# A change to a kernel

A Trainium2 kernel in raw Bass. Each change is traced through the code before it is run; then its result is given, and at the end why.

## The inputs

From the reference program:

~~~python
D_MODEL = 2048
BATCH = 1
SEQ = 256
DEPTH = 1
DEC_BATCH = 8
DEC_SEQ = 8
PAST_LEN = 1024
PAGE_SIZE = 128
ATT_HEADS = 8
HEAD_DIM = 128
ATT_W = ATT_HEADS * HEAD_DIM
SSM_W = D_MODEL - ATT_W
SSM_GROUP = 16
SSM_GROUPS = SSM_W // SSM_GROUP
SSM_STATE = 64
D_FF = 5632
CONV_W = 3
Q_BLOCK = 128
N_MOD = 6
IN_COLS = 3 * ATT_W + SSM_W + 2 * D_MODEL
DN_ALPHA = (2.0 * DEPTH) ** 0.25
DN_BETA = (8.0 * DEPTH) ** -0.25
LN_EPS = 1e-5
SB_BIAS_LO = -7.0
SB_BIAS_HI = -5.0
kernel_name = 'stick_breaking_s5_hybrid_step'
~~~

The reference program's inputs, by name, type and shape:

~~~text
x_prompt: float32 [1, 256, 2048]
x_sample: float32 [8, 8, 2048]
cache_k: float32 [1, 80, 128, 8, 128]
cache_v: float32 [1, 80, 128, 8, 128]
state_ssm_re: float32 [1, 8, 64, 64]
state_ssm_im: float32 [1, 8, 64, 64]
state_conv: float32 [1, 8, 2, 11264]
page_table: int32 [8, 8]
c_prompt: float32 [1, 2048]
c_sample: float32 [8, 2048]
w_ada: float32 [1, 2048, 12288]
b_ada: float32 [1, 12288]
w_in: float32 [1, 2048, 8192]
w_att_br: float32 [1, 1024, 2048]
w_ssm_br: float32 [1, 1024, 2048]
w_out: float32 [1, 2048, 2048]
sb_bias: float32 [1, 8]
ssm_a_re: float32 [1, 64, 64]
ssm_a_im: float32 [1, 64, 64]
ssm_log_dt: float32 [1, 64]
ssm_b_re: float32 [1, 64, 64, 16]
ssm_b_im: float32 [1, 64, 64, 16]
ssm_c_re: float32 [1, 64, 16, 64]
ssm_c_im: float32 [1, 64, 16, 64]
ssm_d: float32 [1, 1024]
w_glu: float32 [1, 1024, 1024]
b_glu: float32 [1, 1024]
ln1_g: float32 [1, 2048]
ln1_b: float32 [1, 2048]
w_up: float32 [1, 2048, 11264]
conv_w: float32 [1, 3, 11264]
conv_b: float32 [1, 11264]
w_down: float32 [1, 5632, 2048]
ln2_g: float32 [1, 2048]
ln2_b: float32 [1, 2048]
~~~

## The kernel

This version passes the check below. Parts that the changes do not touch are left out, as marked.

~~~python
import math
import concourse.bass as bass
from concourse import mybir
P = 128
F32 = mybir.dt.float32
F32R = mybir.dt.float32r
I32 = mybir.dt.int32
ALU = mybir.AluOpType
ACT = mybir.ActivationFunctionType
ds = bass.ds
D = 2048
NP = 256
SB, ST = 8, 8
T = NP + SB * ST
HEADS, HD = 8, 128
AW = HEADS * HD
SW = D - AW
GROUPS, GC, GS = 64, 16, 64
FF = 5632
PAGE, PAGES = 128, 8
KD = D // P
KA = AW // P
# ... lines 23 to 26 left out
CP = NP // CHUNK
# ... lines 28 to 32 left out
SCALE = HD ** -0.5
EXT = 2 + NP + SB * (2 + ST)
QUARTERS = [12, 12, 10, 10]
TWO_PI = (6.28125, 0.0019350051879882812, 2.0 * math.pi - 6.28125 - 0.0019350051879882812)
ROUND = 1.5 * 2.0 ** 23
PI_IN = 3.1415925
# ... lines 39 to 45 stand in the diff
    def begin(self, index, per_pass, first=0):
        self.index, self.per_pass, self.k, self.first = index, per_pass, 0, first
    def end(self, passes):
        assert self.k == self.per_pass, (self.k, self.per_pass)
        self.count, self.index = self.count + passes * self.per_pass, None
    def mark(self, instruction):
        instruction.then_inc(self.sem, 1)
        if self.index is None:
            self.count += 1
        else:
            self.k += 1
    def settle(self):
        at = self.count if self.index is None else self.index * self.per_pass + (self.count - self.first * self.per_pass + self.k)
        self.eng.wait_ge(self.sem, at)
    def step(self, instruction):
        self.mark(instruction)
        self.settle()
def hybrid_step(nc, x_prompt, x_sample, cache_k, cache_v, state_ssm_re, state_ssm_im, state_conv, page_table,
# ... lines 64 to 69 left out
    S = {}
    def sem(name):
        S[name] = nc.alloc_semaphore(name)
        return S[name]
    base = (nc.sbuf_base + 127) // 128 * 128
    def at(name, shape, offset, dtype=F32):
        return nc.alloc_sbuf_tensor_at(name, shape, dtype, offset=base + offset)
    CH = T * 4
    small, r_x, r_h = 0, 16384, 16384 + KD * CH
    r_ring = r_h + 2 * KD * CH
    r_split = r_ring + RING * KD * P * 4
    r_u = r_split + 4 * KD * P * 4
    r_q, r_k, r_v = r_u + KA * CH, r_u + 2 * KA * CH, r_u + 3 * KA * CH
    r_vtok = r_v + KA * CH
    r_attl = r_vtok + 3 * AW * 4
    r_tail = r_attl + KA * CH
# ... lines 86 to 88 left out
    ident = at("ident", [P, P], small + 5568)
    mean_of = at("mean_of", [P, P], small + 6080)
    later = at("later", [P, P], small + 6592)
    ones = at("ones", [P, P], small + 7104)
    r_small2 = small + 7616
    masks = at("masks", [P, 384], small + 13312)
    lam8 = at("lam8", [P, 3, GROUPS], small + 14848)
    bias_h = at("bias_h", [P, HEADS], small + 15616)
    sign = at("sign", [P, 2], small + 15648)
    pages = at("pages", [1, SB * PAGES], small + 15680, I32)
    mask_new = at("mask_new", [ST, HEADS * ST], small + 15936)
    xT = at("xT", [P, KD, T], r_x)
    hH, hL = (at(n, [P, KD, T], r_h + i * KD * CH, F32R) for i, n in enumerate(("hH", "hL")))
    ring = [at(f"ring{i}", [P, KD, P], r_ring + i * KD * P * 4) for i in range(RING)]
    wH = [at(f"wH{i}", [P, KD, P], r_split + 2 * i * KD * P * 4, F32R) for i in range(2)]
    wL = [at(f"wL{i}", [P, KD, P], r_split + (2 * i + 1) * KD * P * 4, F32R) for i in range(2)]
    wH.append(at("wH2", [P, KD, P], r_vtok, F32R))
    wL.append(at("wL2", [P, KD, P], r_vtok + KD * P * 4, F32R))
    projT = at("projT", [P, 4 * KA, T], r_u)
# ... lines 108 to 112 left out
    zeros = at("zeros", [112, AW], r_u + 8704 + 24576 + 512)
    r_tail2 = r_vtok + 16384
# ... lines 115 to 122 left out
    cHL = at("cHL", [P, KD, 2 * NC], r_small2, F32R)
    ada_rows = at("ada_rows", [2 * NC, BLOCK], r_small2 + 1152)
    add_up = at("add_up", [2 * NC, NC], r_small2 + 3200)
    pows = [at(f"pow{n}", [P, GROUPS, CHUNK + 1], r_u + i * 2304) for i, n in enumerate(("R", "I"))]
    revs = [at(f"rev{n}", [P, GROUPS, CHUNK], r_u + 4608 + i * 2048) for i, n in enumerate(("R", "I"))]
    b1, b2, c1, c2 = (at(n, [P, GROUPS, GC], r_vtok + i * 4096) for i, n in enumerate(("b1", "b2", "c1", "c2")))
    bb1, bb2, bt = (at(n, [P, GROUPS, GC], r_h + 24576 + i * 4096) for i, n in enumerate(("bb1", "bb2", "bt")))
    V, VT, PT, PX, P_, w1s = (at(n, [P, GB, P], r_u + 8704 + i * 4096)
                              for i, n in enumerate(("V", "VT", "PT", "PX", "Pm", "w1s")))
    o_s = at("o_s", [P, P], r_u + 8704 + 6 * 4096)
# ... lines 133 to 146 stand in the diff
    U = at("U", [P, GROUPS, CT], r_q)
    G = at("G", [P, 2, GROUPS, CT], r_ring)
    Z = at("Z", [P, 2, GROUPS, CT + 1], r_ring + 20480)
# ... lines 150 to 160 left out
    h0 = at("h0", [P, 2, GROUPS, SB], r_vtok)
    t1 = at("t1", [P, 2, GROUPS], r_vtok + 4096)
    t2 = at("t2", [P, 2, GROUPS], r_vtok + 4096 + 512)
    u1 = at("u1", [P, GROUPS, SB], r_vtok + 5120)
    zf = at("zf", [P, GROUPS, SB], r_vtok + 7168)
    fin = at("fin", [GROUPS, NC, P], r_small2)
    ytk = at("ytk", [P, 3, SW], r_ring)
    ypre = [at(f"ypre{i}", [P, T], r_vtok + i * CH) for i in range(2)]
    ygl = [at(f"ygl{i}", [P, T], r_vtok + (2 + i) * CH) for i in range(2)]
    ygH, ygL = at("ygH", [P, KA, T], r_q, F32R), at("ygL", [P, KA, T], r_k, F32R)
    sH, sL = at("sH", [P, KA, T], r_u, F32R), at("sL", [P, KA, T], r_vtok, F32R)
    merged = at("merged", [P, KD, T], r_q)
    gate = [at(f"gate{i}", [P, T], r_tail + i * CH) for i in range(2)]
    part = [at(f"part{i}", [P, T], r_tail + (2 + i) * CH) for i in range(2)]
    mH, mL = (at(n, [P, KD, T], r_h + i * KD * CH, F32R) for i, n in enumerate(("mH", "mL")))
    centred_sq = at("centred_sq", [P, KD, T], r_u)
    mu, var, sd, rstd, newton = (at(n, [P, T], r_u + (KD + i) * CH) for i, n in enumerate(("mu", "var", "sd", "rstd", "newton")))
    res = [at(f"res{i}", [P, T], r_u + (KD + 5 + i) * CH) for i in range(2)]
    conv_raw = at("conv_raw", [2 * JF, SB * 2, P], r_u + (KD + 7) * CH)
    conv_st = at("conv_st", [P, SB * 2, 2 * JF], r_small2)
    fH, fL = (at(n, [P, QUARTERS[0], T], r_u + i * QUARTERS[0] * CH, F32R) for i, n in enumerate(("fH", "fL")))
# ... lines 182 to 184 left out
    cvV, cvG = (at(n, [P, EXT], r_f + (4 + i) * EB) for i, n in enumerate(("cvV", "cvG")))
# ... lines 186 to 189 left out
    bank = [nc.alloc_psum_tensor(f"bank{i}", [P, 512], F32) for i in range(8)]
# ... lines 191 to 193 left out
    p_d = nc.dram_tensor("p_d", (BATCHES, P, GB * P), F32).ap()
    taps_d = nc.dram_tensor("taps_d", (P + 112, SW), F32).ap()
    for name in ("c_landed x_landed params_landed ssm_landed pages_landed silu_ready ident_ready consts_ready "
# ... lines 197 to 203 stand in the diff
                 "glu_gate s_ready m_gate m_read merged_ready m_hi m_ready x_pre mean_done centred squared var_done var_ready "
                 "sd_ready rstd_ready normed h2_ready conv_landed halo conv_ev gelu_done f_ready ext_read rows_ready down_ready "
                 "rows_stored y_out angle_ready c_split bias_spread").split():
        sem(name)
    ring_landed = [sem(f"ring_landed{i}") for i in range(RING)]
    kpage_landed = [sem(f"kpage_landed{i}") for i in range(KSLOTS)]
# ... lines 210 to 225 left out
    for q, nj in enumerate(QUARTERS):
# ... lines 227 to 237 left out
    w_glu_d = w_glu[0].rearrange("(k p) c -> p k c", p=P)
    w_out_d = w_out[0].rearrange("(k p) c -> p k c", p=P)
    w_up_d = w_up[0].rearrange("(k p) c -> p k c", p=P)
# ... lines 241 to 246 stand in the diff
        n = passes_of[stage]
        with eng.Fori(0, n - 1) as i:
            if own:
# ... lines 250 to 254 left out
    def samples(ap):
        return ap[:, NP:T].rearrange("p (b t) -> p b t", b=SB)
    def late(t):
        return t[:, NP + 2:EXT].rearrange("p (b t) -> p b t", b=SB)[:, :, 0:ST]
    def per_sample(ap):
        return ap.unsqueeze(2).to_broadcast([P, SB, ST])
# ... lines 261 to 277 left out
    def proj_turns():
        for first, dst in ((0, stage), (3 * KA, vtok), (2 * KA, stage)):
            for half in range(2):
                for t in range(3):
                    rows = min(P, T - t * P)
                    yield ([(projT[:, first + 4 * half + c, t * P:t * P + rows], P) for c in range(4)], rows,
# ... lines 284 to 290 left out
        for first in (0, 4, 8):
# ... lines 292 to 294 left out
        for first in range(0, SB * 2, 4):
            yield ([(conv_raw[:, first + r, :], 2 * JF) for r in range(4)], P, conv_st[:, first:first + 4, :])
    def rows_out_turns():
        for first in range(0, NC * 2, 4):
# ... lines 299 to 310 left out
    with block:
        @block.sync
        def _(sp):
            sp.dma_start(crows[0:1, :], c_prompt).then_inc(S["c_landed"], 16)
            sp.dma_start(crows[1:NC, :], c_sample).then_inc(S["c_landed"], 16)
            def load(n, s, K, src):
                sp.wait_ge(S["split_done"], n + 1)
                alone(sp)
                sp.dma_start(ring[s][:, 0:K, :], src).then_inc(ring_landed[s], 16)
            def load_unit(n, s, block_no, unit):
                sp.wait_ge(S["split_done"], n + 1)
                alone(sp)
# ... lines 323 to 335 left out
            def proj_pass(i, column):
                for x, (kind, m) in enumerate(items):
# ... lines 338 to 341 left out
            with sp.Fori(0, 2) as i:
                proj_pass(i, i * (4 * P) + 3 * AW)
# ... lines 344 to 354 left out
                return ds(sp.value_load(pages[0:1, ds(i * PAGES + p, 1)], min_val=0, max_val=n_phys - 1), 1)
            def attend(i, front=True, back=True):
                j = i - 1
# ... lines 358 to 367 stand in the diff
                            sp.dma_start(vpage[n][:], cv[page(j, n)].rearrange("n t c -> (n t) c")).then_inc(vpage_landed[n], 16)
            attend(0, back=False)
            with sp.Fori(1, SB) as i:
                attend(i)
            attend(SB, front=False)
            sp.wait_ge(S["s_pv"], SB + 1)
            sp.wait_ge(S["att_p"], HEADS + 1)
# ... lines 375 to 380 left out
            with sp.Fori(0, BATCHES) as i:
                sp.wait_ge(S["g_done"], i + 1)
                sp.dma_start(Uraw[:], u_chunks[:, :, ds(i * P, P)]).then_inc(S["uraw_landed"], 16)
                sp.dma_start(W1[:], w1_d[ds(i, 1)].rearrange("o p (g m) -> (o p) g m", m=P)).then_inc(S["w1_landed"], 16)
            sp.wait_ge(S["g_done"], BATCHES + 1)
            sp.wait_ge(S["taps_stored"], 16 * BATCHES)
            sp.wait_ge(S["p_stored"], 16 * BATCHES)
            with sp.Fori(0, BATCHES) as i:
                sp.wait_ge(S["y_done"], i + 1)
# ... lines 390 to 395 left out
            yt = y_tok[0:NP].rearrange("(t p) d -> p t d", p=P)
            sp.dma_start(ytk[:, 0:2, :], yt).then_inc(S["ytk_landed"], 16)
            sp.dma_start(ytk[0:SB * ST, 2, :], y_tok[NP:T]).then_inc(S["ytk_landed"], 16)
# ... lines 399 to 402 left out
            with sp.Fori(0, KD) as i:
                load(i * 4 + MERGE, 0, KD, w_in_d[:, :, ds(i * P + 3 * AW + SW, P)])
                load(i * 4 + (MERGE + 1), 1, KA, w_att_d[:, :, ds(i * P, P)])
                load(i * 4 + (MERGE + 2), 2, KD, w_in_d[:, :, ds(i * P + 3 * AW + SW + D, P)])
# ... lines 407 to 430 left out
            sp.dma_start(y_sample.rearrange("b t d -> (b t) d"), ytok[0:SB * ST, 2, :]).then_inc(S["y_out"], 16)
# ... lines 432 to 434 left out
        def _(pool):
            g = nc.gpsimd
            for name in ("w_saved", "y_saved"):
                pool.sem_inc(S[name], 1)
# ... lines 439 to 451 left out
            for first in (0, 256):
                own.mark(g.affine_select(out=masks[:, first:first + P], in_=masks[:, first:first + P], compare_op=ALU.is_gt,
                                         fill=-1.0, base=0, pattern=[[1, P]], channel_multiplier=-1))
            mn = mask_new[:].rearrange("k (h q) -> k h q", h=HEADS)
            own.mark(g.affine_select(out=mn, in_=mn, compare_op=ALU.is_gt, fill=-1.0, base=0,
                                     pattern=[[0, HEADS], [1, ST]], channel_multiplier=-1))
# ... lines 458 to 462 left out
            with pool.Fori(0, BATCHES) as i:
# ... lines 464 to 476 left out
                alone(pool)
# ... lines 478 to 481 left out
                pool.sem_inc(S["w_saved"], 1)
                own.end(BATCHES)
            f = 4 + 8 + KD
            def store_rows(prompt, sample, src, name):
                pool.dma_start(prompt.rearrange("(t p) c -> p t c", p=P), src[:, 0:2, :]).then_inc(S[name], 16)
                pool.dma_start(sample, src[0:SB * ST, 2, :]).then_inc(S[name], 16)
            pool.wait_ge(S["flips_read"], f + 6)
            store_rows(u_tok[0:NP], u_tok[NP:T], stage, "u_stored")
# ... lines 490 to 492 left out
            store_rows(k_prompt[0, 0].rearrange("t h d -> t (h d)"), k_sample[0].rearrange("b t h d -> (b t) (h d)"), stage, "k_stored")
            pool.wait_ge(S["chunk_done"], 2 + GLU)
# ... lines 495 to 500 stand in the diff
                last = g.tensor_copy(bias_q[:].rearrange("p (h q) -> p h q", q=ST)[:, :, q], bias_h[:])
# ... lines 502 to 514 stand in the diff
                    own.step(g.tensor_copy(sR[:, PAGES - 2, :], sS[:, PAGES - 1, :]))
                    for p in range(PAGES - 3, -1, -1):
                        ins = g.tensor_tensor(sR[:, p, :], sR[:, p + 1, :], sS[:, p + 1, :], ALU.add)
# ... lines 518 to 521 left out
            attend(0, back=False)
            with pool.Fori(1, SB) as i:
                own.begin(i, 7, first=1)
                attend(i)
                own.end(SB - 1)
            attend(SB, front=False)
            pool.wait_ge(S["s_pv"], SB + 1)
            with pool.Fori(0, BATCHES) as i:
                pool.wait_ge(S["uraw_landed"], i * 16 + 16)
                pool.wait_ge(S["ug_flipped"], i + 1)
                alone(pool)
# ... lines 533 to 537 left out
            with pool.Fori(0, BATCHES) as i:
                pool.wait_ge(S["y_done"], i + 1)
# ... lines 540 to 547 left out
                pool.sem_inc(S["y_saved"], 1)
# ... lines 549 to 559 left out
            for q, nj in enumerate(QUARTERS):
                with pool.Fori(0, nj // 2) as i:
                    own.begin(i, 8)
                    for cc in range(4):
                        block_no = i * 2 + (j0 + cc // 2 + (cc % 2) * JF)
                        tail = ext[cc][:, NP + 2:EXT].rearrange("p (b t) -> p b t", b=SB)
# ... lines 566 to 570 left out
                        own.mark(g.tensor_copy(rows_out[:, 0:2, ds(block_no, 1)], ext[cc][:, NP:NP + 2].unsqueeze(2)))
                        pool.wait_ge(acc_free[cc % 2], i * 2 + (nth_pair(first_of[f"up{q}"]) + cc // 2 + 2))
                        own.mark(g.tensor_copy(rows_out[:, 2:2 + 2 * SB, ds(block_no, 1)].rearrange("p (b i) o -> p b (i o)", b=SB), tail[:, :, ST:ST + 2]))
# ... lines 574 to 583 left out
        def _(pe):
            t = nc.tensor
            turned = [0]
            def turn(turns, ready=None):
                for n, (sources, rows, _) in enumerate(turns):
# ... lines 589 to 593 left out
                    for src, w in sources:
                        k = src.shape[0]
                        last = t.transpose(b[0:rows, c:c + w], src, ident[0:k, 0:k])
                        c += w
                    last.then_inc(S["flipped"], 1)
                    turned[0] += 1
# ... lines 600 to 606 stand in the diff
            turn(setup[:12], {0: lambda: pe.wait_ge(S["silu_ready"], 1), 1: lambda: pe.wait_ge(S["params_landed"], 9 * 16),
                              3: lambda: pe.wait_ge(S["ssm_landed"], 11 * 16)})
            def ada_unit(n, buf, block_no, unit):
                pe.wait_ge(S["split_done"], n + (1 + RING))
                if unit == 0:
                    pe.wait_ge(S["ada_copied"], block_no + 1)
                    alone(pe)
# ... lines 614 to 631 left out
            with pe.Fori(UNITS, 2 * UNITS) as i:
                for u in range(UNITS):
                    ada_unit(i * UNITS + u, u % 2, i, u)
                for e in range(2):
# ... lines 636 to 638 left out
                    for gg in range(GB):
                        t.transpose(bank[4 + gg // 4][:, (gg % 4) * P:(gg % 4 + 1) * P], V[:, gg, :], ident[:])
# ... lines 641 to 643 left out
                    last.then_inc(S["w_flipped"], 1)
# ... lines 645 to 660 left out
            with pe.Fori(0, KA) as i:
                for x, (kind, m) in enumerate(items):
# ... lines 663 to 671 left out
            turn(proj_turns())
            pe.wait_ge(S["consts_ready"], 1)
            pe.wait_ge(S["flips_read"], turned[0])
# ... lines 675 to 681 stand in the diff
                        last = t.transpose(bank[h // 4][:, (h % 4) * P:(h % 4 + 1) * P], kpage[p % KSLOTS][:, h * HD:(h + 1) * HD], ident[:])
                    last.then_inc(S["k_flipped"], 1)
# ... lines 684 to 746 stand in the diff
            attend(SB, front=False)
            pe.wait_ge(S["att_s"], SB + 1)
            with pe.Fori(0, BATCHES) as i:
                pe.wait_ge(S["ug_ready"], i + 1)
                alone(pe)
                for gg in range(GB):
                    last = t.transpose(bank[4][:, gg * CT:(gg + 1) * CT], Ug[:, gg, :], ident[0:CT, 0:CT])
                last.then_inc(S["ug_flipped"], 1)
# ... lines 755 to 761 left out
                last.then_inc(S["g_done"], 1)
# ... lines 763 to 768 left out
            with pe.Fori(0, BATCHES) as i:
# ... lines 770 to 777 left out
                last.then_inc(S["y_done"], 1)
            pe.wait_ge(S["y_read"], BATCHES + 1)
            pe.wait_ge(S["ytk_landed"], 32)
            for c in range(KA):
                if c >= 4:
                    pe.wait_ge(S["y_pre"], c - 3)
                for tt in range(3):
                    rows = min(P, T - tt * P)
                    last = t.transpose(bank[4 + c % 4][:, tt * P:tt * P + rows], ytk[0:rows, tt, c * P:(c + 1) * P], ident[0:rows, 0:rows])
# ... lines 787 to 808 left out
            for q, nj in enumerate(QUARTERS):
# ... lines 810 to 819 left out
            turn(y_turns())
        @block.scalar
        def _(act):
# ... lines 823 to 828 stand in the diff
            for s in acc_free:
                act.sem_inc(s, 1)
            act.dma_start(xrows[:, 0:2, :], x_prompt[0].rearrange("(t p) d -> p t d", p=P)).then_inc(S["x_landed"], 16)
            act.dma_start(xrows[0:SB * ST, 2, :], x_sample.rearrange("b t d -> (b t) d")).then_inc(S["x_landed"], 16)
# ... lines 833 to 837 left out
            for v, (b, c) in enumerate(((ssm_b_re, ssm_c_re), (ssm_b_im, ssm_c_im), (ssm_b_re, ssm_c_re))):
# ... lines 839 to 841 left out
            act.dma_start(bias_h[:], sb_bias.to_broadcast([P, HEADS])).then_inc(S["bias_landed"], 16)
            def split_high(n, cc, K, n4, buf=None):
                act.wait_ge(ring_landed[cc], n4 * 16 + 16)
                act.wait_ge(S["chunk_done"], n + 1 if buf is None else n)
                a.activation(wH[cc % 2 if buf is None else buf][:, 0:K, :], ring[cc][:, 0:K, :], ACT.Copy).then_inc(S["hi_done"], 1)
# ... lines 847 to 857 left out
            def copy_rows(n, block_no):
                act.wait_ge(S["chunk_done"], n + 3)
                act.wait_ge(S["ada_turned"], block_no + 1)
                a.activation(ada_rows[:], bank[2][0:2 * NC, :], ACT.Copy).then_inc(S["ada_copied"], 1)
# ... lines 862 to 877 left out
            def ssm_pass(i, last=False):
                ada_pass(i, last)
                for e in range(2):
                    b = i * 2 + (e - 2 * UNITS)
                    act.wait_ge(S["w_flipped"], b + 2)
                    act.wait_ge(S["w_saved"], b + 1)
                    a.activation(w1s[:, 0:4, :].rearrange("p g m -> p (g m)"), bank[4][:], ACT.Copy)
                    a.activation(w1s[:, 4:8, :].rearrange("p g m -> p (g m)"), bank[5][:], ACT.Copy)
                    a.activation(o_s[:], bank[6][:, 0:P], ACT.Copy).then_inc(S["w_read"], 1)
# ... lines 887 to 895 left out
            def proj_pass(i, last=False):
                for x, (kind, m) in enumerate(items):
                    n = i * ITEMS + (PROJ + x)
                    if kind == "chunk":
                        act.wait_ge(S["chunk_done"], n + 3)
                        a.activation(projT[:, ds(i * 4 + m, 1), :].rearrange("p o t -> p (o t)"),
                                     bank[m % 2][:, 0:T], ACT.Copy).then_inc(acc_free[m % 2], 1)
# ... lines 903 to 911 left out
            def attend(i, front=True, back=True):
                j = i - 1
                def read_page(p):
# ... lines 915 to 923 stand in the diff
                        act.wait_ge(S["p_exp_in"], j + 1)
                        own.step(a.activation(pe_[:], pe_[:], ACT.Exp))
                        a.activation(pe_[:], pe_[:], ACT.Ln, bias=1.0).then_inc(S["p_ln"], 1)
                        a.activation(se[:], se[:], ACT.Ln, bias=1.0).then_inc(S["s_ln"], 1)
                    if back and p == 5:
                        act.wait_ge(S["p_arg"], j + 1)
# ... lines 930 to 935 stand in the diff
                attend(i)
                own.end(SB - 1)
            attend(SB, front=False)
            with act.Fori(0, BATCHES) as i:
                act.wait_ge(S["ug_flipped"], i + 2)
                a.activation(U[:, ds(i * GB, GB), :].rearrange("p g c -> p (g c)"), bank[4][:, 0:GB * CT], ACT.Copy).then_inc(S["u_ready"], 1)
            with act.Fori(0, BATCHES) as i:
                act.wait_ge(S["y_done"], i + 2)
                act.wait_ge(S["y_saved"], i + 1)
                for half in range(2):
                    for g4 in range(4):
                        last = a.activation(Yt[:, :, half * 4 + g4, :],
                                            bank[4 + half][0:CT, g4 * P:(g4 + 1) * P].rearrange("c (s n) -> c s n", n=GC), ACT.Copy)
# ... lines 949 to 984 left out
            for q, nj in enumerate(QUARTERS):
                n0 = first_of[f"up{q}"]
                def up_pass(i, next_ks, n0=n0, conv=conv, q=q):
                    for cc in range(4):
# ... lines 989 to 991 left out
                        a.activation(ext[cc][:, 2:2 + NP], b[:, 0:NP], ACT.Copy).then_inc(S["conv_ev"], 1)
                        tail = ext[cc][:, NP + 2:EXT].rearrange("p (b t) -> p b t", b=SB)
                        a.activation(tail[:, :, 2:2 + ST], samples(b), ACT.Copy).then_inc(acc_free[cc % 2], 1)
# ... lines 995 to 1005 left out
        def _(dve):
            v = nc.vector
            own = Own(dve, S["own_dve"])
            for name in ("ada_mod", "kt_dve", "s_e_in", "att_p", "att_s", "g_read", "x_pre", "f_ready"):
                dve.sem_inc(S[name], 1)
            dve.sem_inc(S["split_done"], RING)
            dve.sem_inc(S["ext_read"], 4)
            MUL, ADD, SUB = ALU.mult, ALU.add, ALU.subtract
# ... lines 1014 to 1030 left out
            v.tensor_tensor(cHL[:, :, NC:2 * NC], cT[:], cHL[:, :, 0:NC].bitcast(F32), SUB).then_inc(S["c_split"], 1)
# ... lines 1032 to 1053 left out
            def step(ins):
                own.mark(ins)
                steps[0] += 1
                if steps[0] % 5 == 0:
                    piece()
                own.settle()
# ... lines 1060 to 1136 left out
            v.tensor_tensor(bb2[:], bb2[:], bt[:], SUB).then_inc(S["prep_dve"], 1)
# ... lines 1138 to 1140 left out
            def state_weights(b):
# ... lines 1142 to 1144 left out
                dve.wait_ge(S["w_flipped"], b + 1)
# ... lines 1146 to 1166 left out
            def modulate(k, shift, scale, high, low, ready, tmp):
# ... lines 1168 to 1171 left out
                v.tensor_tensor(low[:, k, :], tmp, high[:, k, :].bitcast(F32), SUB).then_inc(ready, 1)
# ... lines 1173 to 1188 left out
            def proj_pass(i, last=False):
                for x, (kind, m) in enumerate(items):
# ... lines 1191 to 1207 left out
            dve.wait_ge(S["bias_landed"], 16)
            dve.wait_ge(S["bias_spread"], 1)
            new = sS[0:ST, PAGES, :]
            def attend(i, front=True, back=True):
                j = i - 1
                def read_page(p):
                    dve.wait_ge(S["k_flipped"], i * PAGES + (p + KSLOTS + 1))
# ... lines 1215 to 1225 stand in the diff
                    own.step(v.tensor_scalar(pz[:], bank[4][:, 0:384], SCALE, bias_h[:, ds(j, 1)], MUL, ADD))
                    v.scalar_tensor_tensor(out=pe_[:], in0=pz[:], scalar=-1.0, in1=pz[:], op0=MUL, op1=ALU.min).then_inc(S["p_exp_in"], 1)
                def softplus():
                    dve.wait_ge(S["s_ln"], j + 1)
                    own.mark(v.scalar_tensor_tensor(out=sS[:], in0=sz[:], scalar=0.0, in1=se[:], op0=ALU.max, op1=ADD))
                    dve.wait_ge(S["p_ln"], j + 1)
                    own.step(v.scalar_tensor_tensor(out=pS[:], in0=pz[:], scalar=0.0, in1=pe_[:], op0=ALU.max, op1=ADD))
                    v.scalar_tensor_tensor(out=new, in0=mask_new[:], scalar=1.0, in1=new, op0=ADD, op1=MUL).then_inc(S["s_s"], 1)
# ... lines 1234 to 1244 stand in the diff
                    dve.wait_ge(S["p_pv"], j + 2)
# ... lines 1246 to 1253 stand in the diff
                steps = {0: scores, 3: softplus, 5: log_weights} if back else {}
                for p in range(PAGES):
                    if p in steps:
                        steps[p]()
                    if front:
                        read_page(p)
                    if back and p == 0:
                        head_scores()
                if back:
                    outputs()
            attend(0, back=False)
            with dve.Fori(1, SB) as i:
                own.begin(i, 10, first=1)
                attend(i)
                own.end(SB - 1)
            attend(SB, front=False)
            with dve.Fori(0, BATCHES) as i:
# ... lines 1271 to 1274 left out
                dve.wait_ge(S["g_done"], i + 2)
# ... lines 1276 to 1284 left out
            with dve.Fori(0, CP) as c:
# ... lines 1286 to 1294 left out
                v.tensor_tensor(Z[:, :, :, ds(c + 1, 1)].rearrange("p v g o -> p v (g o)"), t1[:],
                                G[:, :, :, ds(c, 1)].rearrange("p v g o -> p v (g o)"), ADD).then_inc(S["state_step"], 1)
                dve.wait_ge(S["state_step"], c + 1)
# ... lines 1298 to 1306 left out
            for c in range(KA):
# ... lines 1308 to 1312 left out
                if c >= 1:
                    dve.wait_ge(S["y_gelu"], c)
                    own.step(v.tensor_copy(ygH[:, c - 1, :], ygl[(c - 1) % 2][:]))
                    v.tensor_tensor(ygL[:, c - 1, :], ygl[(c - 1) % 2][:], ygH[:, c - 1, :].bitcast(F32), SUB).then_inc(S["y_ready"], 1)
# ... lines 1317 to 1319 left out
            v.tensor_tensor(ygL[:, c - 1, :], ygl[(c - 1) % 2][:], ygH[:, c - 1, :].bitcast(F32), SUB).then_inc(S["y_ready"], 1)
            start_stream(GLU, ks_of["glu"])
            for m in range(KA):
# ... lines 1323 to 1329 left out
                v.tensor_tensor(sL[:, m, :], part[0][:], sH[:, m, :].bitcast(F32), SUB).then_inc(S["s_ready"], 1)
# ... lines 1331 to 1345 left out
            for k in range(KD):
                own.step(v.tensor_copy(mH[:, k, :], merged[:, k, :]))
                v.tensor_tensor(mL[:, k, :], merged[:, k, :], mH[:, k, :].bitcast(F32), SUB).then_inc(S["m_ready"], 1)
# ... lines 1349 to 1368 left out
            def layer_norm(nth, g0, b0):
                dve.wait_ge(S["mean_done"], nth + 1)
                own.step(v.tensor_copy(mu[:], bank[2][:, 0:T]))
                for k in range(KD):
                    v.tensor_tensor(xT[:, k, :], xT[:, k, :], mu[:], SUB).then_inc(S["centred"], 1)
# ... lines 1374 to 1394 left out
            for q, nj in enumerate(QUARTERS):
                n0 = first_of[f"up{q}"]
                def up_pass(i, next_ks):
                    for cc in range(4):
# ... lines 1399 to 1411 left out
                        if cc % 2:
# ... lines 1413 to 1418 left out
                            v.tensor_tensor(fL[:, ds(j, 1), :], prod[:].unsqueeze(1), fH[:, ds(j, 1), :].bitcast(F32), SUB).then_inc(S["f_ready"], 1)
# ... lines 1420 to 1463 left out
~~~

## The check

Each version is built for the chip and then run in the instruction-level simulator with its race detector on. The run must end, and the outputs must be finite and agree with the reference within bounds. A version can fail by a data race, a semaphore race, a deadlock, NaN or inf, wrong values, a read of memory that it has not written, or a refusal by the build. The simulator fills memory that was never written with NaN and refuses most reads of bytes that still belong to an earlier tile. The race detector takes semaphore waits and drains, with what follows from them, as order. Queue order serves between TensorE's matmuls and transposes, except in the row-tile case below; on another engine it does not order a compute instruction's write after an earlier compute instruction's read, whatever the distance. It also counts as data races, when nothing orders them, two engines on one PSUM bank and 32-partition quadrant, reads included; two matmuls from different row tiles of one tiling mode into one bank and quadrant; and two Pool instructions in which different Q7 cores both read or both write the same 16 partitions, the cores being counted from each operand's start partition. A wait on an engine's compute instruction covers its earlier compute instructions. Most reads of SBUF or PSUM bytes last written under another tensor's name are refused, padding included.

## Change 1, to the kernel above

~~~diff
--- before.py
+++ after.py
@@ -39,7 +39,7 @@
 LOG_2 = (0.693359375, math.log(2.0) - 0.693359375)
 RING = 4
 BLOCK = 512
-KSLOTS = 4
+KSLOTS = 3
 class Own:
     def __init__(self, eng, sem):
         self.eng, self.sem, self.count, self.index = eng, sem, 0, None
@@ -133,14 +133,17 @@
     vtok = at("vtok", [P, 3, AW], r_vtok)
     stage = at("stage", [P, 3, AW], r_attl)
     vpage = [at(f"vpage{i}", [P, AW], r_ring + i * 4096) for i in range(PAGES)]
-    kpage = [at(f"kpage{i}", [P, AW], o) for i, o in enumerate((r_split, r_split + 4096, r_tail, r_vtok + 2 * AW * 4))]
+    kpage = [at(f"kpage{i}", [P, AW], o) for i, o in enumerate((r_split, r_split + 4096, r_vtok + 2 * AW * 4))]
     kTp = [at(f"kTp{i}", [P, HEADS, PAGE], r_split + 8192 + i * 4096) for i in range(2)]
     HQ = HEADS * ST
     sz, se, sS, sR = (at(n, [P, PAGES + 1, HQ], r_split + 16384 + i * 2304) for i, n in enumerate(("sz", "se", "sS", "sR")))
     pz, pe_, pS = (at(n, [P, 384], r_split + 25600 + i * 1536) for i, n in enumerate(("pz", "pe_", "pS")))
-    kh = at("kh", [P, NP], r_split + 30208)
-    vh = at("vh", [P, 2, HD], r_split + 31232)
-    knew = at("knew", [P, HEADS, ST], r_split + 32256)
+    q_block = at("q_block", [P, HEADS * (HQ + ST)], r_split + 30208)
+    z_rows = at("z_rows", [HQ, PAGES, PAGE], r_tail)
+    zn_rows = at("zn_rows", [HQ, ST], r_small2 + 5120)
+    o_rows = at("o_rows", [ST, AW], r_split + 16384 + 2 * 2304)
+    kh = at("kh", [P, NP], r_small2 + 4096)
+    vh = at("vh", [P, 2, HD], r_tail + 4096)
     bias_q = at("bias_q", [P, HQ], r_split + 32512)
     vnew = at("vnew", [ST, AW], r_small2)
     attH, attL = at("attH", [P, KA, T], r_v, F32R), at("attL", [P, KA, T], r_attl, F32R)
@@ -197,7 +200,7 @@
                  "flipped flips_read ada_copied ada_turned ada_mod prep_act prep_dve v_ready w_flipped w_read "
                  "w1_stored taps_stored p_stored zeros_stored p_ready mod_ready h_ready hi_done split_done chunk_done own_act "
                  "own_dve own_pool ytk_turned proj_ready u_stored v_stored k_stored vtok_read "
-                 "head_staged pz_done state_step bias_landed carried w_saved y_saved p_exp_in p_ln p_s p_cs p_arg p_w p_pv att_p knew_staged vnew_landed "
+                 "head_staged pz_done state_step bias_landed carried w_saved y_saved p_exp_in p_ln p_s p_cs p_arg p_w p_pv att_p q_staged z_copied zn_copied z_turned pv_rows o_act o_dve vnew_landed "
                  "k_flipped kt_dve kt_act scored s_z s_e_in s_ln s_s s_r s_cs s_arg s_w s_pv att_s zn_done "
                  "uraw_landed w1_landed ug_ready w2_ready ug_flipped u_ready g_done g_read h0_landed scanned "
                  "kt_landed pt_landed us_ready y_done y_read y_stored state_stored ytk_landed y_pre y_gelu y_ready "
@@ -241,6 +244,8 @@
     w_down_d = w_down[0].rearrange("(k p) c -> p k c", p=P)
     def wide(t):
         return t[:].rearrange("p k c -> p (k c)").rearrange("p (k c) -> p k c", c=BLOCK)
+    def last_in_slot(p):
+        return p - KSLOTS if p >= KSLOTS else max(range(p, PAGES, KSLOTS)) - PAGES
     def alone(eng):
         eng.sem_inc(S["carried"], 1)
     def passes(eng, stage, own, per_pass, body):
@@ -358,10 +363,10 @@
                 for p in range(PAGES):
                     if front:
                         here = page(i, p)
-                        sp.wait_ge(S["k_flipped"], i * PAGES + p + 1)
+                        sp.wait_ge(S["k_flipped"], i * PAGES + (last_in_slot(p) + 1 + KSLOTS))
                         sp.dma_start(kpage[p % KSLOTS][:], ck[here].rearrange("n t c -> (n t) c")).then_inc(kpage_landed[p % KSLOTS], 16)
                     if back and p == PAGES // 2 - 1:
-                        sp.wait_ge(S["s_pv"], j + 1)
+                        sp.wait_ge(S["pv_rows"], j + 1)
                         sp.dma_start(vnew[:], vs[ds(j, 1)].rearrange("b t c -> (b t) c")).then_inc(S["vnew_landed"], 16)
                     if back and p >= PAGES // 2:
                         for n in (2 * p - PAGES, 2 * p - PAGES + 1):
@@ -495,6 +500,7 @@
             own.mark(g.memset(sR[:], 0.0))
             own.mark(g.memset(sz[:], 0.0))
             own.mark(g.memset(se[:], 0.0))
+            own.mark(g.memset(q_block[:], 0.0))
             own.step(g.memset(sS[:], 0.0))
             pool.wait_ge(S["bias_landed"], 16)
             for q in range(ST):
@@ -502,13 +508,14 @@
             last.then_inc(S["bias_spread"], 1)
             def attend(i, front=True, back=True):
                 j = i - 1
+                if front:
+                    pool.wait_ge(S["scored"], i * PAGES + 2)
+                    g.tensor_copy(q_block[:].rearrange("p (h c) -> p h c", h=HEADS)[:, :, 0:ST],
+                                  projT[:, KA:2 * KA, ds(i * ST + NP, ST)]).then_inc(S["q_staged"], 1)
                 if back:
                     pool.wait_ge(S["p_pv"], j + 1)
                     own.step(g.tensor_copy(kh[:].unsqueeze(1), projT[:, ds(j + 2 * KA, 1), 0:NP]))
                     g.tensor_copy(vh[:], vtok[:, 0:2, ds(j * HD, HD)]).then_inc(S["head_staged"], 1)
-                if front:
-                    pool.wait_ge(S["zn_done"], i + 1)
-                    g.tensor_copy(knew[:], projT[:, 2 * KA:3 * KA, ds(i * ST + NP, ST)]).then_inc(S["knew_staged"], 1)
                 if back:
                     pool.wait_ge(S["s_s"], j + 1)
                     alone(pool)
@@ -600,7 +607,7 @@
             pe.sem_inc(S["ada_turned"], 1)
             pe.sem_inc(S["chunk_done"], 2)
             pe.sem_inc(S["k_flipped"], KSLOTS)
-            for name in ("scored", "g_done", "y_done", "ug_flipped", "p_pv", "zn_done", "s_pv", "w_flipped"):
+            for name in ("scored", "g_done", "y_done", "ug_flipped", "p_pv", "zn_done", "s_pv", "w_flipped", "z_turned", "pv_rows"):
                 pe.sem_inc(S[name], 2 if name == "scored" else 1)
             pe.wait_ge(S["ident_ready"], 1)
             setup = list(setup_turns())
@@ -675,7 +682,7 @@
             def attend(i, front=True, back=True):
                 j = i - 1
                 def flip(p):
-                    pe.wait_ge(kpage_landed[p % KSLOTS], i * (16 * PAGES // KSLOTS) + 16 * (p // KSLOTS + 1))
+                    pe.wait_ge(kpage_landed[p % KSLOTS], i * (16 * len(range(p % KSLOTS, PAGES, KSLOTS))) + 16 * (p // KSLOTS + 1))
                     pe.wait_ge(S["kt_dve"], i * PAGES + (p + 1))
                     pe.wait_ge(S["kt_act"], i * PAGES + (p + 1))
                     for h in range(HEADS):
@@ -684,63 +691,92 @@
                 def score(p):
                     pe.wait_ge(S["kt_dve"], i * PAGES + (p + 2))
                     pe.wait_ge(S["kt_act"], i * PAGES + (p + 2))
-                    if p == 0:
+                    if p % 4 == 0:
+                        pe.wait_ge(S["z_copied"], i * 2 + (p // 4 + 1))
+                    for h in range(HEADS):
+                        last = t.matmul(bank[7][0:HQ, (p % 4) * PAGE:(p % 4 + 1) * PAGE], q_block[:, h * HQ:(h + 1) * HQ],
+                                        kTp[p % 2][:, h, :], start=(h == 0), stop=(h == HEADS - 1))
+                    last.then_inc(S["scored"], 1)
+                def new_scores():
+                    pe.wait_ge(S["q_staged"], i + 1)
+                    alone(pe)
+                    for h in range(HEADS):
+                        last = t.matmul(bank[6][0:HQ, 0:ST], q_block[:, h * HQ:(h + 1) * HQ],
+                                        projT[:, 2 * KA + h, ds(i * ST + NP, ST)], start=(h == 0), stop=(h == HEADS - 1))
+                    last.then_inc(S["zn_done"], 1)
+                def turn_scores(first):
+                    pe.wait_ge(S["z_copied"], i * 2 + (first // 4 + 2))
+                    if first == 0:
                         pe.wait_ge(S["s_e_in"], i + 1)
-                    for h in range(HEADS):
-                        a = p * HQ + h * ST
-                        last = t.matmul(bank[2][:, a:a + ST], kTp[p % 2][:, h, :],
-                                        projT[:, KA + h, ds(i * ST + NP, ST)], start=True, stop=True)
-                    last.then_inc(S["scored"], 1)
+                    alone(pe)
+                    for p in range(first, first + 4):
+                        t.transpose(bank[2][:, p * HQ:(p + 1) * HQ], z_rows[:, p, :], ident[0:HQ, 0:HQ])
                 def head_scores():
                     pe.wait_ge(S["head_staged"], j + 1)
                     pe.wait_ge(S["att_p"], j + 1)
+                    pe.wait_ge(S["att_s"], j + 1)
                     q = projT[:, ds(j + KA, 1), :].rearrange("p o t -> p (o t)")
                     t.matmul(bank[4][:, 0:NP], kh[:, 0:P], q[:, 0:NP], start=True, stop=True)
                     t.matmul(bank[4][:, NP:NP + P], kh[:, P:NP], q[:, P:NP], start=True, stop=True).then_inc(S["pz_done"], 1)
                 def sums():
+                    pe.wait_ge(S["s_s"], j + 1)
                     pe.wait_ge(S["p_s"], j + 1)
-                    t.matmul(bank[5][:, 0:384], later[:], pS[:], start=True, stop=False)
-                    t.matmul(bank[5][:, P:NP], ones[:], pS[:, NP:NP + P], start=False, stop=True).then_inc(S["p_cs"], 1)
-                    pe.wait_ge(S["s_s"], j + 1)
+                    alone(pe)
+                    t.matmul(bank[4][0:ST, 384:384 + HQ], later[0:ST, 0:ST], sS[0:ST, PAGES, :], start=True, stop=True)
+                    t.matmul(bank[4][:, 0:384], later[:], pS[:], start=True, stop=False)
+                    t.matmul(bank[4][:, P:NP], ones[:], pS[:, NP:NP + P], start=False, stop=True).then_inc(S["p_cs"], 1)
                     t.matmul(bank[3][:], later[:], sS[:, 0:PAGES, :].rearrange("p a c -> p (a c)"), start=True, stop=False)
                     t.matmul(bank[3][:], ones[0:ST, :], sS[0:ST, PAGES:PAGES + 1, :].to_broadcast([ST, PAGES, HQ]), start=False, stop=False)
-                    t.matmul(bank[7][0:ST, HQ:2 * HQ], later[0:ST, 0:ST], sS[0:ST, PAGES, :], start=True, stop=True)
                     pe.wait_ge(S["s_r"], j + 1)
                     t.matmul(bank[3][:], ones[:], sR[:, 0:PAGES, :].rearrange("p a c -> p (a c)"), start=False, stop=True).then_inc(S["s_cs"], 1)
                 def outputs():
                     pe.wait_ge(S["p_w"], j + 1)
+                    pe.wait_ge(S["s_w"], j + 1)
                     t.matmul(bank[4][:, 0:NP], vh[:, 0, :], pe_[:, 0:NP], start=True, stop=False)
                     t.matmul(bank[4][:, P:NP], vh[:, 1, :], pe_[:, NP:NP + P], start=False, stop=True).then_inc(S["p_pv"], 1)
-                    pe.wait_ge(S["s_w"], j + 1)
-                    pe.wait_ge(S["att_s"], j + 1)
+                    if front:
+                        pe.wait_ge(S["zn_copied"], i + 1)
                     pe.wait_ge(S["vnew_landed"], j * 16 + 16)
                     for p in range(PAGES):
                         pe.wait_ge(vpage_landed[p], j * 16 + 16)
+                    alone(pe)
                     for h in range(HEADS):
-                        o = bank[6][:, h * ST:(h + 1) * ST]
+                        o = bank[5 + h // 4][0:ST, (h % 4) * HD:(h % 4 + 1) * HD]
                         for p in range(PAGES):
-                            t.matmul(o, vpage[p][:, h * HD:(h + 1) * HD], se[:, p, h * ST:(h + 1) * ST], start=(p == 0), stop=False)
-                        last = t.matmul(o, vnew[:, h * HD:(h + 1) * HD], se[0:ST, PAGES, h * ST:(h + 1) * ST], start=False, stop=True)
+                            t.matmul(o, se[:, p, h * ST:(h + 1) * ST], vpage[p][:, h * HD:(h + 1) * HD], start=(p == 0), stop=False)
+                        last = t.matmul(o, se[0:ST, PAGES, h * ST:(h + 1) * ST], vnew[:, h * HD:(h + 1) * HD], start=False, stop=True)
+                    last.then_inc(S["pv_rows"], 1)
+                def turn_outputs():
+                    pe.wait_ge(S["o_act"], j + 1)
+                    pe.wait_ge(S["o_dve"], j + 1)
+                    pe.wait_ge(S["att_p"], j + 2)
+                    alone(pe)
+                    for h in range(HEADS):
+                        last = t.transpose(bank[4][:, 512 - HQ + h * ST:512 - HQ + (h + 1) * ST], o_rows[:, h * HD:(h + 1) * HD], ident[0:ST, 0:ST])
                     last.then_inc(S["s_pv"], 1)
                 for p in range(PAGES):
                     if front:
                         flip(p)
                     if back and p == 0:
                         head_scores()
+                    if front and p == 0:
+                        new_scores()
                     if front and p:
                         score(p - 1)
                     if back and p == 4:
                         sums()
+                    if front and p == 5:
+                        turn_scores(0)
                     if back and p == 7:
                         outputs()
                 if front:
                     score(PAGES - 1)
-                    pe.wait_ge(S["knew_staged"], i + 1)
+                    turn_scores(4)
+                    pe.wait_ge(S["zn_copied"], i + 1)
                     alone(pe)
-                    for h in range(HEADS):
-                        last = t.matmul(bank[7][0:ST, h * ST:(h + 1) * ST], knew[:, h, :],
-                                        projT[:, KA + h, ds(i * ST + NP, ST)], start=True, stop=True)
-                    last.then_inc(S["zn_done"], 1)
+                    t.transpose(bank[3][0:ST, 0:HQ], zn_rows[:], ident[0:HQ, 0:HQ]).then_inc(S["z_turned"], 1)
+                if back:
+                    turn_outputs()
             attend(0, back=False)
             with pe.Fori(1, SB) as i:
                 attend(i)
@@ -823,6 +859,7 @@
             a = nc.scalar
             own = Own(act, S["own_act"])
             act.sem_inc(S["ada_copied"], 1)
+            act.sem_inc(S["z_copied"], 1)
             act.sem_inc(S["w_read"], 1)
             act.sem_inc(S["kt_act"], 1)
             act.sem_inc(S["y_read"], 1)
@@ -915,9 +952,19 @@
                     act.wait_ge(S["k_flipped"], i * PAGES + (p + KSLOTS + 1))
                     act.wait_ge(S["scored"], i * PAGES + (p + 1))
                     a.activation(kTp[p % 2][:, 4:8, :].rearrange("p h k -> p (h k)"), bank[1][:], ACT.Copy).then_inc(S["kt_act"], 1)
+                def copy_scores(first):
+                    act.wait_ge(S["scored"], i * PAGES + (first + 6))
+                    act.wait_ge(S["z_turned"], i + 1)
+                    a.activation(z_rows[:, first:first + 4, :].rearrange("p a k -> p (a k)"), bank[7][0:HQ, :], ACT.Copy).then_inc(S["z_copied"], 1)
                 for p in range(PAGES):
                     if front:
                         read_page(p)
+                    if front and p == 0:
+                        act.wait_ge(S["zn_done"], i + 2)
+                        act.wait_ge(S["z_turned"], i + 1)
+                        a.activation(zn_rows[:], bank[6][0:HQ, 0:ST], ACT.Copy).then_inc(S["zn_copied"], 1)
+                    if front and p == 4:
+                        copy_scores(0)
                     if back and p == 1:
                         act.wait_ge(S["s_e_in"], j + 2)
                         own.mark(a.activation(se[:], se[:], ACT.Exp))
@@ -930,6 +977,11 @@
                         a.activation(pe_[:], pe_[:], ACT.Exp).then_inc(S["p_w"], 1)
                         act.wait_ge(S["s_arg"], j + 1)
                         a.activation(se[:], se[:], ACT.Exp).then_inc(S["s_w"], 1)
+                if back:
+                    act.wait_ge(S["pv_rows"], j + 2)
+                    a.activation(o_rows[:, 0:512], bank[5][0:ST, :], ACT.Copy).then_inc(S["o_act"], 1)
+                if front:
+                    copy_scores(4)
             attend(0, back=False)
             with act.Fori(1, SB) as i:
                 own.begin(i, 2, first=1)
@@ -1215,11 +1267,10 @@
                     dve.wait_ge(S["scored"], i * PAGES + (p + 1))
                     v.tensor_copy(kTp[p % 2][:, 0:4, :].rearrange("p h k -> p (h k)"), bank[0][:]).then_inc(S["kt_dve"], 1)
                 def scores():
-                    dve.wait_ge(S["scored"], j * PAGES + (PAGES + 2))
+                    dve.wait_ge(S["z_turned"], j + 2)
                     own.mark(v.scalar_tensor_tensor(out=sz[:, 0:PAGES, :], in0=bank[2][:].rearrange("p (a c) -> p a c", a=PAGES), scalar=SCALE,
                                                     in1=bias_q[:].unsqueeze(1).to_broadcast([P, PAGES, HQ]), op0=MUL, op1=ADD))
-                    dve.wait_ge(S["zn_done"], j + 2)
-                    own.step(v.scalar_tensor_tensor(out=sz[0:ST, PAGES, :], in0=bank[7][0:ST, 0:HQ], scalar=SCALE, in1=bias_q[0:ST, :], op0=MUL, op1=ADD))
+                    own.step(v.scalar_tensor_tensor(out=sz[0:ST, PAGES, :], in0=bank[3][0:ST, 0:HQ], scalar=SCALE, in1=bias_q[0:ST, :], op0=MUL, op1=ADD))
                     v.scalar_tensor_tensor(out=se[:], in0=sz[:], scalar=-1.0, in1=sz[:], op0=MUL, op1=ALU.min).then_inc(S["s_e_in"], 1)
                 def head_scores():
                     dve.wait_ge(S["pz_done"], j + 1)
@@ -1234,11 +1285,11 @@
                     v.scalar_tensor_tensor(out=pS[:], in0=masks[:], scalar=1.0, in1=pS[:], op0=ADD, op1=MUL).then_inc(S["p_s"], 1)
                 def log_weights():
                     dve.wait_ge(S["p_cs"], j + 1)
-                    own.step(v.tensor_tensor(pz[:], pz[:], bank[5][:, 0:384], SUB))
+                    own.step(v.tensor_tensor(pz[:], pz[:], bank[4][:, 0:384], SUB))
                     v.scalar_tensor_tensor(out=pe_[:], in0=masks[:], scalar=1e30, in1=pz[:], op0=MUL, op1=ADD).then_inc(S["p_arg"], 1)
                     dve.wait_ge(S["s_cs"], j + 1)
                     own.mark(v.tensor_tensor(se[:, 0:PAGES, :], sz[:, 0:PAGES, :], bank[3][:].rearrange("p (a c) -> p a c", a=PAGES), SUB))
-                    own.step(v.tensor_tensor(sz[0:ST, PAGES, :], sz[0:ST, PAGES, :], bank[7][0:ST, HQ:2 * HQ], SUB))
+                    own.step(v.tensor_tensor(sz[0:ST, PAGES, :], sz[0:ST, PAGES, :], bank[4][0:ST, 384:384 + HQ], SUB))
                     v.scalar_tensor_tensor(out=se[0:ST, PAGES, :], in0=mask_new[:], scalar=1e30, in1=sz[0:ST, PAGES, :], op0=MUL, op1=ADD)\
                         .then_inc(S["s_arg"], 1)
                 def outputs():
@@ -1246,8 +1297,10 @@
                     o = bank[4][:, 0:NP].unsqueeze(1)
                     own.step(v.tensor_copy(attH[:, ds(j, 1), 0:NP], o))
                     v.tensor_tensor(attL[:, ds(j, 1), 0:NP], o, attH[:, ds(j, 1), 0:NP].bitcast(F32), SUB).then_inc(S["att_p"], 1)
+                    dve.wait_ge(S["pv_rows"], j + 2)
+                    v.tensor_copy(o_rows[:, 512:], bank[6][0:ST, :]).then_inc(S["o_dve"], 1)
                     dve.wait_ge(S["s_pv"], j + 2)
-                    o = bank[6][:, 0:HQ].rearrange("p (h q) -> p h q", q=ST)
+                    o = bank[4][:, 512 - HQ:].rearrange("p (h q) -> p h q", q=ST)
                     cols = ds(j * ST + NP, ST)
                     own.step(v.tensor_copy(attH[:, :, cols], o))
                     v.tensor_tensor(attL[:, :, cols], o, attH[:, :, cols].bitcast(F32), SUB).then_inc(S["att_s"], 1)
~~~

### Trace

1. The diff, in order.
 - `KSLOTS` 4→3; `kpage` loses `r_tail`.
 - `knew` goes; `q_block`, `z_rows`, `zn_rows`, `o_rows` arrive; `kh` and `vh` move.
 - Semaphores: `knew_staged` out; `q_staged z_copied zn_copied z_turned pv_rows o_act o_dve` in.
 - SP: slot wait through `last_in_slot`; `vnew` waits on `pv_rows`.
 - Pool: memset and fill of `q_block`.
 - PE: scores to bank 7, new scores to bank 6, transposes to banks 2 and 3, sums in banks 4 and 3, outputs in banks 5 and 6, turned into bank 4.
 - ACT: copies to `zn_rows`, `z_rows`, `o_rows`. DVE: operands from banks 3, 4 and 6.

2. Bytes. `q_block` is 576*4 = 2304, from r_split+30208 to 32512, where `bias_q` begins. `vnew` ends at r_small2+4096, `kh` at 5120, `zn_rows` at 5152; small+7616+5152 = 12768, below `masks` at 13312. `z_rows` takes r_tail+0..4096 and `vh` 4096..5120, the extent `gate` and `part` already use (4*1280). No growth.

3. `z_rows` lies over the end of `stage` (12288 bytes against KA*CH = 10240). Could ACT overwrite rows that the `k_stored` DMA still reads? The old `kpage2` was DMA-written there on the first trip with no printed local wait, so a wait for it would sit in the left-out SP lines before `attend`. ACT writes only after `scored`, which follows `kpage_landed`, hence those SP waits. No printed line opposes the order.

4. `o_rows` is r_split+20992..25088, on top of `sS` (20992..23296) and of 1792 bytes of `sR`, its pages 0 to 6. Does a later read see foreign bytes? `softplus` rewrites `sS[:]` whole. Pool rewrites `sR` page 6, then 5 down to 0. Page 7 starts at 23296+1792 = 25088, just past `o_rows`, so its memset zeros survive.

5. Order of that overlay. Both writers wait `pv_rows >= j+2`; PE reaches that increment after `sums`, which waited `s_s` and `s_r`, so DVE and Pool are finished with `sS` and `sR`. PE reads `o_rows` after `o_act` and `o_dve` reach j+1. DVE waits `s_pv >= j+2` before the next `softplus`, and Pool waits the next `s_s`. The overlay closes.

6. Page slots. `last_in_slot` for p=0,1,2 gives -2,-1,-3. At i=0 the waits are 2,3,1 against an initial 3; p=3 waits 4, which is flip 0. At i=1, p=0 waits 8-2+4 = 10, seven flips, ending with page 6 of slot 0. At p=2 the wait is 9, through page 5. Landings per sample are 3,3,2: at i=1, p=2, `flip` waits 32+16 = 48, the third load of slot 2. At i=7, p=7 it waits 336+48 = 384 = 24 loads of slot 1. The 3-slot arithmetic agrees.

7. `q_block` values. Head h is stored at columns 72h..72h+8 and the window is 64h..64h+64, so it sits at relative 8h..8h+8. Head h-1 ends at 72h-64, at most 64h for h up to 7; head h+1 begins beyond the window. Other columns are zero from the memset, settled by the following `own.step`. Rows come out as 8h+q, matching `bias_q`. The refill waits `scored >= i*8+2`, all earlier scores (initial 2), and `new_scores` precedes those on PE.

8. Bank 7. `score(0)` waits `z_copied >= 2i+1`, met by the initial 1 and then by the second copy of the last sample. `score(4)` waits 2i+2, the first copy. ACT copies after `scored` 8i+6 and 8i+10, four and eight pages. A `start` on a later page clears only bits, not data, as the Trainium skill's PSUM page states, so finished columns stay readable.

9. Banks 2 and 3. `turn_scores(0)` waits `z_copied` 2i+2 and `s_e_in` i+1, so DVE has read the last sample. The bank 3 transpose of `zn_rows` [64,8] gives [8,64]; with a back half, `outputs` waited `s_w`, which follows `s_arg`, after DVE's bank 3 read. `sums` next writes bank 3 after `s_s`, later than the `scores` read. `z_rows` and `zn_rows` are refilled only after `z_turned >= i+1`.

10. Bank 4 holds four things. `head_scores` waits `att_s` and `att_p` j+1. `sums` waits `s_s` and `p_s`, after the `pz` read. DVE reads 0:384 and 384:448 before `s_arg`; `outputs` waits `p_w` and `s_w`. The turn into 448:512 waits `att_p >= j+2`, after both reads of 0:256. Would `start=True` on 0:384 spoil 384:448? Data remains and nothing accumulates there afterwards.

11. Banks 5 and 6. `new_scores` writes bank 6 after the previous `turn_outputs` waited `o_dve`. ACT reads it at `zn_done >= i+2` (initial 1); `outputs` waits `zn_copied >= i+1` when `front`. ACT reads bank 5 and DVE bank 6, different banks, after `pv_rows`. Both are released by `o_act` and `o_dve` before reuse. Output orientation: `se` [128,8] against `vpage` [128,128] gives [8,128]; eight K=8 transposes give [128,8], in h,q order.

12. Deadlock, middle trip i=4, j=3. Pool stages q after 34 `scored`, then `kh`. PE does flip 0, head scores, new scores. ACT copies page 0 and the new scores, then exponentials at p=1. DVE `softplus` precedes page 3; PE `sums` follows score 3. ACT's copy at p=4 needs only score 3, which PE issues before `sums`. `score(4)` then needs that copy. After page 7, ACT waits `pv_rows`, issued before score 7, then copies scores; PE turns them and only then waits `o_act`, `o_dve`, `att_p`. No cycle appears. First trip: `z_turned` 1 and `z_copied` 1 are initial. Last trip i=8: `z_turned >= 9` is 1+8, with only the back half.

13. Bookkeeping and legality. ACT still marks 2 and DVE's marks keep their number; Pool's added copy is unmarked, and its memset is counted outside the loop. `vnew` and the `vpage` loads follow the `pv_rows >= j+1` wait in SP order. New PSUM reads are on ACT and DVE; Pool touches SBUF only. K=8 and K=64 operands start at partition 0, so no second row tile arises. All new semaphores have one incrementing engine.

14. Forecast. No fault stands. The riskiest new access is `o_rows` over `sS` and `sR`; it closes by `s_pv >= j+2` on DVE and by the full rewrites. What remains are left-out setup waits and prior users of r_small2 and r_tail. A pass is expected.

Verdict before the run: it passes the check (chance of passing: 85 in 100).

### Result

The version passed the check.

## Why change 1 passed

A near version failed with a data race:

~~~text
RaceCondition: Single-core race (core 0)
WRITE(kpage0_121) without proper synchronization with prior op WRITE(kpage0_121) that updates kpage_landed0 to 48, but this WRITE only waited on kpage_landed0 >= 32. Both are SDMA packets (numbered per (queue, engine) ring, over the whole run, in the order their producers registered them): prior is packets on HWDGE queue of SP (qSPDynamicHW) engines 0,1,2,3,4,5,6,7,8,9,10,11,12,13,14,15 (#146 on engine 0); current is packets on HWDGE queue of SP (qSPDynamicHW) engines 0,1,2,3,4,5,6,7,8,9,10,11,12,13,14,15 (#148 on engine 0): same ring (engine 0), but no packet from #146 up to (not including) # [cut]
[cut]
~~~

From that version to this one:

~~~diff
--- before.py
+++ after.py
@@ -245,4 +245,6 @@
     def wide(t):
         return t[:].rearrange("p k c -> p (k c)").rearrange("p (k c) -> p k c", c=BLOCK)
+    def last_in_slot(p):
+        return p - KSLOTS if p >= KSLOTS else max(range(p, PAGES, KSLOTS)) - PAGES
     def alone(eng):
         eng.sem_inc(S["carried"], 1)
@@ -362,5 +364,5 @@
                     if front:
                         here = page(i, p)
-                        sp.wait_ge(S["k_flipped"], i * PAGES + p + 1)
+                        sp.wait_ge(S["k_flipped"], i * PAGES + (last_in_slot(p) + 1 + KSLOTS))
                         sp.dma_start(kpage[p % KSLOTS][:], ck[here].rearrange("n t c -> (n t) c")).then_inc(kpage_landed[p % KSLOTS], 16)
                     if back and p == PAGES // 2 - 1:
@@ -681,5 +683,5 @@
                 j = i - 1
                 def flip(p):
-                    pe.wait_ge(kpage_landed[p % KSLOTS], i * (16 * PAGES // KSLOTS) + 16 * (p // KSLOTS + 1))
+                    pe.wait_ge(kpage_landed[p % KSLOTS], i * (16 * len(range(p % KSLOTS, PAGES, KSLOTS))) + 16 * (p // KSLOTS + 1))
                     pe.wait_ge(S["kt_dve"], i * PAGES + (p + 1))
                     pe.wait_ge(S["kt_act"], i * PAGES + (p + 1))
@@ -720,4 +722,5 @@
                     pe.wait_ge(S["s_s"], j + 1)
                     pe.wait_ge(S["p_s"], j + 1)
+                    alone(pe)
                     t.matmul(bank[4][0:ST, 384:384 + HQ], later[0:ST, 0:ST], sS[0:ST, PAGES, :], start=True, stop=True)
                     t.matmul(bank[4][:, 0:384], later[:], pS[:], start=True, stop=False)
~~~

The easiest place to break was the three-slot page ring. Eight pages over three slots do not divide evenly, so the last user of a slot differs from page to page when the sample changes.

In the near version SP waited `i * PAGES + p + 1` on `k_flipped`, which starts at 3. At i=1, p=0 that is 9, or six flips, through page 5. Slot 0 was last filled by page 6, whose landing brings `kpage_landed0` to 48. Six flips prove only page 3 in that slot, hence 32. Those are the message's numbers: a write of `kpage0` that knew only of 32 against one that updates to 48.

`last_in_slot` gives -2, so the wait is now 10, seven flips, and page 6 is landed and read. At p=1 it is 11 instead of 10.

The landing base was wrong as well. `16 * PAGES // KSLOTS` is 42, so slot 0 at i=1 waited 58 where 64 is due, and slot 2 waited 58 where its third load gives 48. `16 * len(range(p % KSLOTS, PAGES, KSLOTS))` gives 48, 48 and 32. The message does not show this second fault. The same diff also adds `alone(pe)` in `sums`; nothing in the printed part of the message concerns it. The rule, a slot's last landing and read before its refill, comes from the code and the message.

The trace in hindsight. The forecast was right. Step 6 decided it: it recounted the waits 10 and 9, and the landings 3, 3, 2 per sample, just where the near version broke. Step 3 rested on left-out lines: that the `k_stored` DMA has finished with `stage` before `z_rows` is written was inferred from the old `kpage` slot at `r_tail`. Step 14 left open the earlier users of `r_small2` and `r_tail`. The passing run settles both doubts for the simulator's check, and with them the `o_rows` overlay of steps 4 and 5 and the bank sharing of steps 8 to 11. It settles nothing about the chip.

To carry over. When a ring's slot count stops dividing the number of items per pass, recompute for each item which earlier item last used its slot and how many landings each slot gets per pass, and test both at the first item of the second pass.
